# A change to a kernel

A Trainium2 kernel in Tile for eight cores. Each change is traced through the code before it is run; then its result is given, and at the end why.

## The inputs

From the reference program:

~~~python
D_MODEL = 1024
BATCH = 1
SEQ = 256
DEPTH = 2
MOBA_HEADS = 8
MOBA_HEAD_DIM = 64
MOBA_WIDTH = MOBA_HEADS * MOBA_HEAD_DIM
MOBA_BLOCK = 256
MOBA_TOPK = 3
ROPE_THETA = 10000.0
RET_HEADS = 4
RET_QK_DIM = 128
RET_V_DIM = 256
RET_QK_WIDTH = RET_HEADS * RET_QK_DIM
RET_V_WIDTH = RET_HEADS * RET_V_DIM
RET_CHUNK = 256
PEER_N_KEYS = 128
PEER_N_EXPERTS = PEER_N_KEYS * PEER_N_KEYS
PEER_HEADS = 8
PEER_KEY_DIM = 256
PEER_TOPK = 16
PEER_TOKEN_CHUNK = 128
DN_ALPHA = (2.0 * DEPTH) ** 0.25
DN_BETA = (8.0 * DEPTH) ** -0.25
LN_EPS = 1e-5
NEG = -1e30
IN_SIZES = (MOBA_WIDTH, MOBA_WIDTH, MOBA_WIDTH, RET_QK_WIDTH, RET_QK_WIDTH, RET_V_WIDTH, RET_V_WIDTH, D_MODEL, D_MODEL)
IN_WIDTH = sum(IN_SIZES)
SPLIT_POINTS = tuple(int(v) for v in np.cumsum(IN_SIZES)[:-1])
kernel_name = 'hybrid_moba_retnet_peer_deepnorm'
_drawn_inputs = setup_float32
def setup_float32(seed: int = 0) -> dict:
    key = jax.random.key(0)
    ks = jax.random.split(key, 14)
    f32 = jnp.float32
    offsets = np.concatenate([[0], np.cumsum(IN_SIZES)])
    col_scale = np.ones((IN_WIDTH,), np.float32)
    col_scale[offsets[2]:offsets[3]] = DN_BETA
    col_scale[offsets[5]:offsets[6]] = DN_BETA
    x = jax.random.normal(ks[0], (BATCH, SEQ, D_MODEL), f32)
    w_in = jax.random.normal(ks[1], (DEPTH, D_MODEL, IN_WIDTH), f32) * (D_MODEL ** -0.5) * jnp.asarray(col_scale)
    w_moba_out = jax.random.normal(ks[2], (DEPTH, MOBA_WIDTH, D_MODEL), f32) * (MOBA_WIDTH ** -0.5) * DN_BETA
    w_ret_out = jax.random.normal(ks[3], (DEPTH, RET_V_WIDTH, D_MODEL), f32) * (RET_V_WIDTH ** -0.5) * DN_BETA
    w_out = jax.random.normal(ks[4], (DEPTH, D_MODEL, D_MODEL), f32) * (D_MODEL ** -0.5) * DN_BETA
    ln1_g = 1.0 + 0.02 * jax.random.normal(ks[5], (DEPTH, D_MODEL), f32)
    ln1_b = 0.02 * jax.random.normal(ks[6], (DEPTH, D_MODEL), f32)
    peer_w_query = jax.random.normal(ks[7], (DEPTH, D_MODEL, PEER_HEADS * PEER_KEY_DIM), f32) * (D_MODEL ** -0.5)
    peer_sub_keys = jax.random.normal(ks[8], (DEPTH, 2, PEER_N_KEYS, PEER_KEY_DIM // 2), f32) * ((PEER_KEY_DIM // 2) ** -0.5)
    peer_u = jax.random.normal(ks[9], (DEPTH, PEER_N_EXPERTS, D_MODEL), f32) * (D_MODEL ** -0.5)
    peer_v = jax.random.normal(ks[10], (DEPTH, PEER_N_EXPERTS, D_MODEL), f32) * DN_BETA
    ln2_g = 1.0 + 0.02 * jax.random.normal(ks[11], (DEPTH, D_MODEL), f32)
    ln2_b = 0.02 * jax.random.normal(ks[12], (DEPTH, D_MODEL), f32)
    return {'x': x, 'w_in': w_in, 'w_moba_out': w_moba_out, 'w_ret_out': w_ret_out, 'w_out': w_out,
            'ln1_g': ln1_g, 'ln1_b': ln1_b, 'peer_w_query': peer_w_query, 'peer_sub_keys': peer_sub_keys,
            'peer_u': peer_u, 'peer_v': peer_v, 'ln2_g': ln2_g, 'ln2_b': ln2_b}
def setup_float32(seed=0):
    import zlib
    import numpy as np
    out = dict(_drawn_inputs(seed))
    spreads = {}
    factors = {}
    for name, (base, spread) in spreads.items():
        noise = np.random.default_rng([zlib.crc32(name.encode()), seed]).standard_normal(out[name].shape)
        drawn = base * np.exp(spread * noise) if base else spread * noise
        out[name] = __import__('jax').numpy.asarray(drawn.astype(out[name].dtype))
    for name, factor in factors.items():
        out[name] = (out[name] * factor).astype(out[name].dtype)
    return out
def setup_inputs():
    return {k: jnp.asarray(v).astype(jnp.bfloat16) for k, v in setup_float32(0).items()}
~~~

## The kernel

This version passes the check below. Parts that the changes do not touch are left out, as marked.

~~~python
import math
import numpy as np
import ml_dtypes
import concourse.bass as bass
from concourse import mybir
from concourse.kernels.custom_comms import mesh
BF = mybir.dt.bfloat16
F32 = mybir.dt.float32
U16 = mybir.dt.uint16
A = mybir.AluOpType
F = mybir.ActivationFunctionType
X = mybir.AxisListType.X
GROUPS = [list(range(8))]
DEPTH = 2
ALPHA = (2.0 * DEPTH) ** 0.25
EPS = 1e-5
I32 = mybir.dt.int32
CANDS = ((0, 2, 16), (2, 4, 8), (4, 8, 4), (8, 16, 1))
NC = sum((a1 - a0) * n for a0, a1, n in CANDS)
NEG = -1e30
C2 = 0.3755048
K1 = -1.25210483 / C2
K0 = 1.87660024 / C2
def input_shard_spec():
    every = ("core_a", "core_b", "hbm")
    return {"peer_u": (None, every, None), "peer_v": (None, every, None)}
def _tables():
# ... lines 28 to 42 left out
    code = [a * 16 + c for a0, a1, n in CANDS for a in range(a0, a1) for c in range(n)]
    ints = np.concatenate([np.arange(128), np.arange(128), np.array(code)]).astype(np.int32)
    small = np.concatenate([np.eye(128), mask, sel.sum(0)], axis=1).astype(b)
    return dict(rope=tab, decay=decay.reshape(4, 2, 128, 256).transpose(0, 2, 1, 3).reshape(4, 128, 512).astype(np.float32),
                sel=sel.astype(b), small=small, ints=np.tile(ints[None], (128, 1)))
def kernel(tc, ins, outs):
# ... lines 49 to 53 left out
    ET = mybir.EngineType
    with ExitStack() as es:
# ... lines 56 to 62 left out
        def mm():
            return pm.tile([128, 512], F32, name="mm")
        def ut():
            return pu.tile([128, 1024], BF, name="ut")
        small = cp.tile([128, 656], BF, name="small")
        ident, mask, selq = small[:, 0:128], small[:, 128:640], small[:, 640:656]
        onesb = cp.tile([128, 128], BF, name="onesb")
# ... lines 70 to 72 left out
        def after(dma, ins):
            tc.add_manual_dep(dma.ins, ins.ins.name, mybir.DependencyInfo(mybir.DependencyClass.Sync, mybir.DependencyReason.DATA), reason="pace")
        def paced(dma, cost=0.8, gate=None, window=2.5):
            if gate is not None:
                after(dma, gate)
            left = window - cost
            for old, c in reversed(recent):
                left -= c
                if left < 0:
                    after(dma, old)
                    break
            recent.append((dma, cost))
            return dma
        xin = [sp.tile([128, 1024], BF, name=f"xin{t}", tag=("P0", "P1")[t]) for t in range(2)]
        for t in range(2):
            nc.sync.dma_start(out=xin[t][:], in_=ins["x"][0].rearrange("(r h i) d -> h r i d", h=2, i=16)[t])
        W = [dict() for _ in range(DEPTH)]
        def load_mixer(l, load):
            w = W[l]
            wi = ins["w_in"][l]
            def cols(c0, n):
                return wi[:, bass.ds(c0, n)].rearrange("(c p) n -> p c n", p=128)
            a = wp.tile([128, 8, 384], BF, name="wA")
            w["A"] = a
# ... lines 97 to 100 left out
            b = wp.tile([128, 8, 448], BF, name="wB")
# ... lines 102 to 110 left out
        def load_g(l, load):
            wi = ins["w_in"][l]
            g = wp.tile([128, 8, 256], BF, name="wG")
            W[l]["G"] = g
            def cols(c0, n):
                return wi[:, bass.ds(c0, n)].rearrange("(c p) n -> p c n", p=128)
            load(nc.sync.dma_start(out=g[:, :, 0:128], in_=cols(4608 + pid * 128, 128)), 1.4)
            load(nc.sync.dma_start(out=g[:, :, 128:256], in_=cols(5632 + pid * 128, 128)), 1.4)
        def load_outs(l, load):
            w = W[l]
            ro = wp.tile([128, 8, 128], BF, name="wRO")
            w["RO"] = ro
            load(nc.sync.dma_start(out=ro[:], in_=ins["w_ret_out"][l][:, bass.ds(pid * 128, 128)].rearrange("(c p) n -> p c n", p=128)), 1.4)
            mo = wp.tile([128, 8, 128], BF, name="wMO")
            w["MO"] = mo
            for k in range(2):
                load(nc.sync.dma_start(out=mo[k * 64:(k + 1) * 64], in_=ins["w_moba_out"][l][:, bass.ds(pid * 128, 128)].rearrange("(c p) n -> p c n", p=64)))
            if l > 0:
                load_wo(l, load)
        def load_wo(l, load):
            wo = wp.tile([128, 1024], BF, name="wO")
            W[l]["O"] = wo
            load(nc.sync.dma_start(out=wo[:], in_=ins["w_out"][l][bass.ds(pid * 128, 128), :]))
        def load_q(l, gate=None):
            w = W[l]
            wq = wp.tile([128, 8, 256], BF, name="wQ")
            w["Q"] = wq
            for k in range(2):
                paced(nc.sync.dma_start(out=wq[:, 4 * k:4 * k + 4], in_=ins["peer_w_query"][l][k * 512:(k + 1) * 512, bass.ds(pid * 256, 256)].rearrange("(c p) n -> p c n", p=128)), gate=gate if k == 0 else None)
        def load_k(l, load):
            w = W[l]
            sk = wp.tile([128, 2, 128], BF, name="wK")
            w["K"] = sk
            load(nc.sync.dma_start(out=sk[:], in_=ins["peer_sub_keys"][l].rearrange("k p d -> p k d")))
        def load_u(l, k0, k1, gate=None):
            us = W[l].setdefault("U", [])
            for k in range(k0, k1):
                u = up.tile([128, 1024], BF, name="wU")
                us.append(u)
                paced(nc.sync.dma_start(out=u[:], in_=ins["peer_u"][l][k * 128:(k + 1) * 128]), gate=gate if k == k0 else None)
        def load_v(l, k0, k1, gate=None):
            if k0 == 0:
                W[l]["V"] = wp.tile([128, 16, 1024], BF, name="wV")
            for k in range(k0, k1):
                paced(nc.sync.dma_start(out=W[l]["V"][:, k], in_=ins["peer_v"][l][k * 128:(k + 1) * 128]), gate=gate if k == k0 else None)
        def gating(ins_):
            gates = [ins_]
            def load(dma, cost=0.8):
                return paced(dma, cost, gates.pop() if gates else None, 3.3)
            return load
        def free_load(dma, cost=0):
            return dma
        nc.scalar.dma_start(out=small[:, 0:128], in_=tabs["small"][:, 0:128])
        rope = cp.tile([128, 2, 288], F32, name="rope")
        sines = cp.tile([128, 2, 192], F32, name="sines")
        decay = cp.tile([128, 2, 256], F32, name="decay")
        nc.sync.dma_start(out=sines[:].rearrange("p t c -> p (t c)"), in_=tabs["rope"][:, :])
        load_mixer(0, free_load)
        lnrow = cp.tile([64, 128], BF, name="lnrow")
# ... lines 170 to 179 left out
        sel = cp.tile([128, 16], BF, name="sel")
        ints = cp.tile([128, 256 + NC], I32, name="ints")
        iotaj = cp.tile([128, 128, 4], BF, name="iotaj")
        nc.gpsimd.iota(iotaj[:], [[1, 128], [0, 4]], base=0, channel_multiplier=0, allow_small_or_imprecise_dtypes=True)
        iota16 = cp.tile([128, 16, 16], BF, name="iota16")
        nc.gpsimd.iota(iota16[:], [[1, 16], [0, 16]], base=0, channel_multiplier=0, allow_small_or_imprecise_dtypes=True)
        ones = cp.tile([128, 128], F32, name="ones")
        nc.vector.memset(ones[:], 1.0 / 1024.0)
        scrap = cp.tile([128, 2], F32, name="scrap")
        mhalf = cp.tile([128, 2], F32, name="mhalf")
        nc.vector.memset(mhalf[:], -0.5)
        nc.vector.memset(scrap[:, bass.ds(pv % 2, 1)], 0.0)
        def warm(n, rhs):
            ps = mm()
            for _ in range(n):
                nc.tensor.matmul(ps[:, 0:rhs.shape[-1]], ident, rhs, start=True, stop=True)
        mqk_ = cp.tile([128, 2, 256], BF, name="mqk")
        nc.gpsimd.memset(mqk_[64:128], 0.0)
        idle = cp.tile([128, 512], BF, name="idle")
# ... lines 199 to 202 left out
        xc = sp.tile([128, 8, 256], BF, name="xc", tag="ohi")
# ... lines 204 to 211 left out
        ln = cp.tile([128, 64], F32, name="ln")
        xs0 = sp.tile([128, 2, 8, 16], F32, name="xo")
        def late_setup():
            for h in range(2):
                nc.vector.tensor_copy(xs0[:, h], xc[:, :, bass.ds(h * 128 + pv * 16, 16)])
            ps = ut()
            nc.tensor.transpose(ps[:, 0:64], lnrow[:], ident[:64, :64])
            nc.vector.tensor_copy(ln[:], ps[:, 0:64])
            gains = ln[:].rearrange("p (n g) -> p n g", n=2)[:, :, 0:16]
            nc.vector.tensor_scalar(out=gains, in0=gains, scalar1=C2, scalar2=None, op0=A.mult)
        def lnpar(which, l):
            o = which * 16 + l * 8
            return ln[:, o:o + 8]
        def transpose_keys(l):
            ps = ut()
            for k in range(2):
                nc.tensor.transpose(ps[:, k * 128:(k + 1) * 128], W[l]["K"][:, k], ident)
            kt = wp.tile([128, 2, 128], BF, name="wKT")
            W[l]["KT"] = kt
            nc.scalar.copy(kt[:].rearrange("p k e -> p (k e)"), ps[:, 0:256])
        todo = []
        def fill(n, engines="a"):
            for k in range(n):
                if not todo:
                    return
                l, i = todo.pop(0)
                if i == 0:
                    W[l]["UT"] = wp.tile([128, 8, 16, 128], BF, name="wUT")
                ps = ut()
                for c in range(8):
                    nc.tensor.transpose(ps[:, c * 128:(c + 1) * 128], W[l]["U"][i][:, c * 128:(c + 1) * 128], ident)
                src = ps[:].rearrange("p (c e) -> p c e", c=8)
                (nc.vector.tensor_copy if engines[k % len(engines)] == "v" else nc.scalar.copy)(W[l]["UT"][:, :, i], src)
        def allgather(out, in_, pattern, stream):
            mesh.tile_mesh_allgather_device(tc, out, in_, pattern, replica_groups=GROUPS, stream=stream)
        def alltoall(out, in_, stream, pattern=None):
            mesh.tile_mesh_alltoall_device(tc, out, in_, pattern, replica_groups=GROUPS, stream=stream)
        def mixer(l, xt, xall, xs):
            w = W[l]
            vv = sp.tile([128, 2, 320], BF, name="vv")
            sg = sp.tile([128, 2, 128], F32, name="sg")
            t12s = [sp.tile([128, 2, 384], BF, name=f"t12_{t}", tag=f"P{t}") for t in range(2)]
            th = sp.tile([128, 2, 128], F32, name="th", tag="tky0")
            qkT = sp.tile([128, 2, 256], BF, name="qkT")
            mqk = mqk_
            sT = sp.tile([128, 2, 256], BF, name="sT")
            pay = sp.tile([128, 384], BF, name="pay")
            aps, bps = [None] * 2, [None] * 2
            def proj_a(t, o=0, n=384, c0=0, c1=8):
                if o == 0 and c0 == 0:
                    aps[t] = [mm()] * 3
                elif l > 0 and t == 1:
                    aps[t] = aps[t][0:o // 128] + [mm()] * 2
                ps = aps[t][o // 128]
                for c in range(c0, c1):
                    nc.tensor.matmul(ps[:, o:o + n], xt(t, c), w["A"][:, c, o:o + n], start=(c == 0), stop=(c == 7))
            def rope_halves(t):
                am = aps[t][2][:, 256:384].rearrange("p (h s j) -> p h s j", h=2, s=2)
                def halves(i):
                    return t12s[t][:, i, 256:384].rearrange("p (h s j) -> p h s j", h=2, s=2)
                nc.vector.tensor_tensor(out=halves(0), in0=am, in1=rope[:, t, 192:224].unsqueeze(1).unsqueeze(1).to_broadcast([128, 2, 2, 32]), op=A.mult)
                nc.vector.tensor_tensor(out=halves(1)[:, :, ::-1], in0=am,
                                        in1=rope[:, t, 224:288].rearrange("p (s j) -> p s j", s=2).unsqueeze(1).to_broadcast([128, 2, 2, 32]), op=A.mult)
            def rope_pairs(t, b0, b1):
                n = b1 - b0
                ar = aps[t][b0][:, b0 * 128:b1 * 128].rearrange("p (b j s) -> p b j s", b=n, s=2)
                def pairs(i):
                    return t12s[t][:, i, b0 * 128:b1 * 128].rearrange("p (b j s) -> p b j s", b=n, s=2)
                nc.vector.tensor_tensor(out=pairs(0), in0=ar, in1=rope[:, t, 0:64].unsqueeze(1).unsqueeze(3).to_broadcast([128, n, 64, 2]), op=A.mult)
                nc.vector.tensor_tensor(out=pairs(1)[:, :, :, ::-1], in0=ar,
                                        in1=rope[:, t, 64:192].rearrange("p (j s) -> p j s", s=2).unsqueeze(1).to_broadcast([128, n, 64, 2]), op=A.mult)
            def sum_moba(t):
                pm_ = mm()
                for b in range(2):
                    for i in range(2):
                        nc.tensor.matmul(pm_[0:64, b * 128:(b + 1) * 128], t12s[t][:, i, 256 + b * 64:320 + b * 64], ident, start=(i == 0), stop=(i == 1))
                nc.scalar.copy(mqk[0:64, :, t * 128:(t + 1) * 128], pm_[0:64, 0:256].rearrange("p (b r) -> p b r", b=2))
            def sum_ret(t):
                pr = mm()
                for b in range(2):
                    for i in range(2):
                        nc.tensor.matmul(pr[:, b * 128:(b + 1) * 128], t12s[t][:, i, b * 128:(b + 1) * 128], ident, start=(i == 0), stop=(i == 1))
                nc.vector.tensor_copy(qkT[:, :, t * 128:(t + 1) * 128], pr[:, 0:256].rearrange("p (b r) -> p b r", b=2))
            def proj_b(t, o=0, n=448, c0=0, c1=8):
                if o == 0 and c0 == 0:
                    bps[t] = mm()
                for c in range(c0, c1):
                    nc.tensor.matmul(bps[t][:, o:o + n], xt(t, c), w["B"][:, c, o:o + n], start=(c == 0), stop=(c == 7))
            def values(t):
                nc.scalar.copy(vv[:, t], bps[t][:, 0:320])
            def silu_a(t):
                nc.scalar.activation(th[:, t], bps[t][:, 320:448], F.Tanh, scale=0.5)
            def silu_b(t):
                nc.vector.scalar_tensor_tensor(out=sg[:, t], in0=th[:, t], scalar=1.0, in1=bps[t][:, 320:448], op0=A.add, op1=A.mult)
            mS, mp, mz, mdg, mpt, mpT = ([None] * 2 for _ in range(6))
            def scores(t):
                mS[t] = S = mm()
                nc.tensor.matmul(S[:, 0:256], mqk[:, 0, t * 128:(t + 1) * 128], mqk[:, 1, :], start=True, stop=False)
                nc.tensor.matmul(S[:, 0:256], ident, mask[:, t * 256:(t + 1) * 256], start=False, stop=True)
            def expo(t):
                n = 256
                nm = sp.tile([128, 1], F32, name=f"nm{t}")
                nc.vector.tensor_reduce(out=nm[:], in_=mS[t][:, 0:n], axis=X, op=A.max, negate=True)
                mp[t] = sp.tile([128, 256], BF, name=f"p{t}")
                mz[t] = sp.tile([128, 1], F32, name=f"z{t}")
                nc.scalar.activation(mp[t][:, 0:n], mS[t][:, 0:n], F.Exp, bias=nm[:], accum_out=mz[t][:])
            rzs = [None] * 2
            def inverse(t):
                rzs[t] = sp.tile([128, 1], F32, name=f"rz{t}")
                nc.vector.reciprocal(rzs[t][:], mz[t][:])
            def diag(t):
                mdg[t] = sp.tile([128, 128], BF, name=f"dg{t}")
                nc.scalar.activation(mdg[t][:], ident, F.Copy, scale=rzs[t][:])
            def probs(t):
                mpt[t] = pt = mm()
                for k in range(2):
                    nc.tensor.matmul(pt[:, k * 128:(k + 1) * 128], mp[t][:, k * 128:(k + 1) * 128], mdg[t][:], start=True, stop=True)
                mpT[t] = sp.tile([128, 256], BF, name=f"pT{t}")
                nc.scalar.copy(mpT[t][:], pt[:, 0:256])
            def attend(t, py):
                for k in range(2):
                    nc.tensor.matmul(py[0:64, t * 128:(t + 1) * 128], vv[:, k, 256:320], mpT[t][:, k * 128:(k + 1) * 128], start=(k == 0), stop=(k == 1))
                nc.scalar.copy(pay[t * 64:(t + 1) * 64, 256:384], py[0:64, t * 128:(t + 1) * 128])
            def ret_scores():
                sps = mm()
                for m in range(2):
                    nc.tensor.matmul(sps[:, m * 256:(m + 1) * 256], qkT[:, 1, m * 128:(m + 1) * 128], qkT[:, 0, :], start=True, stop=True)
                return sps
            def ret_decay(sps):
                sv = sps[:].rearrange("p (m c) -> p m c", m=2)
                for t in range(2):
                    cs = slice(t * 128, (t + 1) * 128)
                    nc.vector.tensor_tensor(out=sT[:, :, cs], in0=sv[:, :, cs], in1=decay[:, :, cs], op=A.mult)
            mv = sp.tile([128, 2, 2], F32, name="mv")
            yps = [None] * 2
            def ret_y(t):
                yps[t] = yp = mm()
                for m in range(2):
                    nc.tensor.matmul(yp[:, 0:256], sT[:, m, t * 128:(t + 1) * 128], vv[:, m, 0:256], start=(m == 0), stop=(m == 1))
            sts = [None] * 2
            def ret_bn(t):
                sts[t] = sp.tile([128, 6], F32, name=f"st{t}")
                nc.vector.bn_stats(sts[t][:], yps[t][:, 0:256])
            rs = sp.tile([128, 2], F32, name="rs")
            def ret_rs():
                for t in range(2):
                    nc.vector.bn_aggr(mv[:, t], sts[t][:])
                ve = sp.tile([128, 2], F32, name="ve")
                nc.vector.tensor_scalar(out=ve[:], in0=mv[:, :, 1], scalar1=EPS, scalar2=None, op0=A.add)
                nc.gpsimd.tensor_tensor(out=rs[:], in0=ve[:], in1=mhalf[:], op=A.pow)
            def ret_norm():
                yr0s = []
                for t in range(2):
                    yr0 = sp.tile([128, 128], F32, name=f"yr0{t}")
                    yr0s.append(yr0)
                    nc.vector.scalar_tensor_tensor(out=yr0[:], in0=yps[t][:, bass.ds((pv % 2) * 128, 128)], scalar=mv[:, t, 0:1], in1=sg[:, t], op0=A.subtract, op1=A.mult)
                psT = ut()
                for t in range(2):
                    yr = sp.tile([128, 128], BF, name=f"yr{t}")
                    nc.vector.tensor_scalar(out=yr[:], in0=yr0s[t][:], scalar1=rs[:, t:t + 1], scalar2=0.5, op0=A.mult, op1=A.mult)
                    nc.tensor.transpose(psT[:, t * 128:(t + 1) * 128], yr[:], ident)
                return nc.vector.tensor_copy(pay[:, 0:256], psT[:, 0:256])
            gp = [None]
            def gate(b, c0=0, c1=8):
                if b == 0 and c0 == 0:
                    gp[0] = mm()
                last = None
                for c in range(c0, c1):
                    last = nc.tensor.matmul(gp[0][:, b * 256:(b + 1) * 256], w["G"][:, c, b * 128:(b + 1) * 128], xall(c), start=(c == 0), stop=(c == 7))
                return last
            if l == 0:
                for b in range(2):
                    for t in range(2):
                        proj_a(t, b * 128, 128)
                        rope_pairs(t, b, b + 1)
                    warm(9, ident)
                for t in range(2):
                    proj_a(t, 256, 128)
                    rope_halves(t)
                for t in range(2):
                    sum_ret(t)
                for t in range(2):
                    sum_moba(t)
                proj_b(0, 0, 320)
                values(0)
                sps = ret_scores()
                proj_b(1, 0, 320)
                values(1)
                ret_decay(sps)
                scores(0)
                scores(1)
                expo(0)
                expo(1)
                ret_y(0)
                ret_y(1)
                proj_b(0, 320, 128)
                silu_a(0)
                proj_b(1, 320, 128)
                gate(0, 0, 2)
                ret_bn(0)
                inverse(0)
                diag(0)
                silu_a(1)
                ret_bn(1)
                inverse(1)
                diag(1)
                ret_rs()
                silu_b(0)
                silu_b(1)
                probs(0)
                probs(1)
                gate(0, 2, 4)
            else:
                proj_a(0, c1=6)
                yield
                proj_a(0, c0=6)
                rope_pairs(0, 0, 2)
                yield
                sum_ret(0)
                proj_b(0)
                yield
                rope_halves(0)
                sum_moba(0)
                values(0)
                silu_a(0)
                proj_a(1, 0, 128)
                rope_pairs(1, 0, 1)
                proj_a(1, 128, 128)
                rope_pairs(1, 1, 2)
                silu_b(0)
                proj_a(1, 256, 128)
                sum_ret(1)
                rope_halves(1)
                proj_b(1, 0, 320, c1=4)
                sps = ret_scores()
                sum_moba(1)
                proj_b(1, 0, 320, c0=4)
                scores(0)
                scores(1)
                values(1)
                ret_decay(sps)
                expo(0)
                expo(1)
                ret_y(0)
                ret_y(1)
                proj_b(1, 320, 128)
                gate(0, 0, 4)
                silu_a(1)
                ret_bn(0)
                inverse(0)
                diag(0)
                ret_bn(1)
                inverse(1)
                diag(1)
                ret_rs()
                silu_b(1)
                probs(0)
                probs(1)
            attend(0, mm())
            attend(1, mm())
            sent = ret_norm()
            ag = sp.tile([128, 8, 384], BF, name="agy", tag="G")
            allgather(ag[:], pay[:], "R p f -> S p R f", "a")
            if l == 0:
                paced(nc.sync.dma_start(out=sel[:], in_=tabs["sel"][bass.ds(pid, 1)].rearrange("o p c -> p (o c)")), 0.1, sent)
                load_wo(0, paced)
                load_u(0, 0, 4)
            else:
                load_u(l, 9, 12, sent)
                load_q(l)
            if l > 0:
                fill(1, "v")
            gate(0, 4, 8)
            gate(1)
            if l == 0:
                late_setup()
            transpose_keys(l)
            xa = sp.tile([128, 2, 8, 16], F32, name="xa")
            nc.vector.tensor_scalar(out=xa[:], in0=xs[:], scalar1=ALPHA, scalar2=None, op0=A.mult)
            if l == 0:
                warm(5, small[:, 128:640])
            tg = sp.tile([128, 512], F32, name="tg", tag="wsend")
            nc.scalar.activation(tg[:], gp[0][:], F.Tanh, scale=0.5)
            if l > 0:
                fill(2, "av")
            ba = [mm(), mm()]
            for R in range(8):
                for t in range(2):
                    nc.tensor.matmul(ba[t][:, 0:128], w["MO"][t * 64:(t + 1) * 64, R], ag[t * 64:(t + 1) * 64, R, 256:384], start=(R == 0), stop=(R == 7))
            br = [mm(), mm()]
            for t in range(2):
                for R in range(8):
                    nc.tensor.matmul(br[t][:, 0:128], w["RO"][:, R], ag[:, R, t * 128:(t + 1) * 128], start=(R == 0), stop=(R == 7))
            g12 = sp.tile([128, 512], F32, name="g12", tag="wrecv0")
            g1, g2 = g12[:, 0:256], g12[:, 256:512]
            mg = sp.tile([128, 2, 8, 16], BF, name="mg")
            for t in range(2):
                cs = slice(t * 128, (t + 1) * 128)
                nc.vector.scalar_tensor_tensor(out=g1[:, cs], in0=tg[:, cs], scalar=1.0, in1=ba[t][:, 0:128], op0=A.add, op1=A.mult)
            for t in range(2):
                cs = slice(t * 128, (t + 1) * 128)
                nc.vector.scalar_tensor_tensor(out=g2[:, cs], in0=tg[:, 256 + t * 128:384 + t * 128], scalar=1.0, in1=br[t][:, 0:128], op0=A.add, op1=A.mult)
                nc.vector.tensor_tensor(out=mg[:, t].rearrange("p r i -> p (r i)"), in0=g1[:, cs], in1=g2[:, cs], op=A.add)
            ms = sp.tile([128, 2, 1024], BF, name="ms", tag="wsend")
            mr = sp.tile([128, 2, 1024], BF, name="mr", tag="wrecv1")
            for p in range(2):
                for n0, n1, copy in (((0, 512, nc.scalar.copy), (512, 1024, nc.vector.tensor_copy)),
                                     ((0, 512, nc.scalar.copy), (512, 768, nc.vector.tensor_copy), (768, 1024, nc.scalar.copy)))[p]:
                    op = mm()
                    nc.tensor.matmul(op[:, 0:n1 - n0], mg[:, p].rearrange("p r i -> p (r i)"), w["O"][:, n0:n1], start=True, stop=True)
                    got = copy(ms[:, p, n0:n1], op[:, 0:n1 - n0])
                alltoall(mr[:, p], ms[:, p], "bc"[p], "R (S q) n -> S (R q) n")
            if l == 0:
                load_u(0, 4, 9, got)
                load_q(0)
                load_u(0, 9, 10)
            else:
                load_u(l, 12, 16, got)
            fill(3, "vaa") if l else fill(4, "va")
            zt = sp.tile([128, 2, 8, 16], F32, name="zt")
            def fetch(p):
                mx = mm()
                for c in range(8):
                    got = nc.tensor.matmul(mx[:, c * 16:c * 16 + 16], mr[:, p, c * 128:(c + 1) * 128], selq, start=True, stop=True)
                nc.vector.scalar_tensor_tensor(out=zt[:, p].rearrange("p c i -> p (c i)"), in0=mx[:, 0:128], scalar=0.5, in1=xa[:, p].rearrange("p c i -> p (c i)"), op0=A.mult, op1=A.add)
                return got
            yield zt, fetch
        def layernorm(z, H, gi, bi, l, x, hi, tag, between, fetch=None):
            n = 16 * H
            def bi_(a):
                return a.unsqueeze(2).to_broadcast([128, H, 8, 16])
            def bc_(a):
                return a.unsqueeze(1).unsqueeze(3).to_broadcast([128, H, 8, 16])
            sq = sp.tile([128, H, 8, 16], BF, name="lnsq" + tag)
            part = sp.tile([128, H, 16], F32, name="lnpart" + tag)
            for h in range(H):
                got = fetch(h) if fetch else None
                nc.scalar.activation(sq[:, h], z[:, h], F.Square)
                nc.vector.tensor_reduce(out=part[:, h], in_=z[:, h].rearrange("p c i -> p i c"), axis=X, op=A.add)
            if H == 2:
                nc.scalar.activation(scrap[:], mhalf[:], F.Gelu_apprx_tanh)
            yield
            sps = mm()
            m = sps[:, 0:n].rearrange("p (h i) -> p h i", h=H)
            e2 = sps[:, 32:32 + n].rearrange("p (h i) -> p h i", h=H)
            nc.tensor.matmul(sps[:, 0:n], ones[:], part[:].rearrange("p h i -> p (h i)"), start=True, stop=True)
            for c in range(8):
                nc.tensor.matmul(sps[:, 32:32 + n], onesb, sq[:, :, c, :], start=(c == 0), stop=(c == 7))
            v = sp.tile([128, H, 16], F32, name="lnv" + tag)
            y = sp.tile([128, H, 16], F32, name="lny" + tag)
            a = sp.tile([128, H, 16], F32, name="lna" + tag)
            d = sp.tile([128, H, 8, 16], F32, name="lnd" + tag)
            nc.vector.tensor_copy(a[:], m)
            nc.vector.tensor_tensor(out=y[:], in0=a[:], in1=a[:], op=A.mult)
            nc.vector.tensor_tensor(out=d[:], in0=z, in1=bi_(a[:]), op=A.subtract)
            nc.vector.scalar_tensor_tensor(out=v[:], in0=e2, scalar=EPS, in1=y[:], op0=A.add, op1=A.subtract)
            nc.vector.tensor_scalar(out=y[:].bitcast(I32), in0=v[:].bitcast(I32), scalar1=-0.5, scalar2=float(0x5f3759df), op0=A.mult, op1=A.add)
            nc.vector.tensor_tensor(out=a[:], in0=y[:], in1=y[:], op=A.mult)
            nc.vector.tensor_tensor(out=a[:], in0=a[:], in1=v[:], op=A.mult)
            nc.gpsimd.tensor_tensor(out=d[:], in0=d[:], in1=bc_(lnpar(gi, l)), op=A.mult)
            nc.vector.scalar_tensor_tensor(out=a[:], in0=a[:], scalar=K1, in1=a[:], op0=A.add, op1=A.mult)
            nc.vector.scalar_tensor_tensor(out=y[:], in0=a[:], scalar=K0, in1=y[:], op0=A.add, op1=A.mult)
            nc.vector.tensor_tensor(out=d[:], in0=d[:], in1=bi_(y[:]), op=A.mult)
            nc.vector.tensor_tensor(out=hi, in0=d[:], in1=bc_(lnpar(bi, l)), op=A.add)
            yield
            between()
            yield nc.vector.tensor_tensor(out=x, in0=d[:], in1=bc_(lnpar(bi, l)), op=A.add)
        def topk(l, p, Ss, pays):
            ky = sp.tile([128, 256], F32, name=f"tky{p}")
            k2 = sp.tile([128, 2, 128], F32, name=f"tk2{p}")
            v = sp.tile([128, 2, 16], F32, name=f"tv{p}")
            nc.vector.scalar_tensor_tensor(out=ky[:].bitcast(I32), in0=Ss[p][:, 0:256].bitcast(I32), scalar=-128, in1=ints[:, 0:256], op0=A.bitwise_and, op1=A.bitwise_or)
            yield
# ... lines 585 to 592 left out
            cd = sp.tile([128, NC], F32, name=f"tcd{p}")
# ... lines 594 to 601 left out
            ixi = sp.tile([128, 2, 16], I32, name=f"tixi{p}")
            fin = sp.tile([128, 16], F32, name=f"tfin{p}")
            c2 = sp.tile([128, NC], F32, name=f"tc2{p}")
            nc.vector.max(fin[:, 0:8], cd[:])
            nf = sp.tile([128, 1], F32, name=f"tnf{p}")
            nc.vector.tensor_scalar(out=ixi[:].rearrange("p s k -> p (s k)"), in0=v[:].rearrange("p s k -> p (s k)").bitcast(I32), scalar1=127, scalar2=None, op0=A.bitwise_and)
            ixb = sp.tile([128, 2, 16], BF, name=f"tixb{p}")
# ... lines 609 to 612 left out
            ixr = sp.tile([128, 2, 16, 16], BF, name=f"tixr{p}")
# ... lines 614 to 617 left out
            abi = sp.tile([128, 2, 16], I32, name=f"tabi{p}")
            nc.vector.tensor_scalar(out=abi[:, 0], in0=fin[:].bitcast(I32), scalar1=4, scalar2=15, op0=A.logical_shift_right, op1=A.bitwise_and)
            nc.vector.tensor_scalar(out=abi[:, 1], in0=fin[:].bitcast(I32), scalar1=15, scalar2=None, op0=A.bitwise_and)
            ab = sp.tile([128, 2, 16], BF, name=f"tab{p}")
            ex = sp.tile([128, 16], F32, name=f"tex{p}")
            zs = sp.tile([128, 1], F32, name=f"tzs{p}")
            ta = sp.tile([128, 16], F32, name=f"tta{p}")
            nc.scalar.activation(ta[:], fin[:], F.Tanh, bias=nf[:], scale=0.5)
            yield
            nc.vector.tensor_copy(ab[:], abi[:])
            yield
            pay = sp.tile([128, 16, 3], BF, name=f"tpay{p}")
            eq = sp.tile([128, 2, 16, 16], BF, name=f"teq{p}")
            nc.vector.tensor_tensor(out=eq[:], in0=ab[:].unsqueeze(2).to_broadcast([128, 2, 16, 16]),
                                    in1=iota16[:].unsqueeze(1).to_broadcast([128, 2, 16, 16]), op=A.is_equal)
            yield
            nc.vector.tensor_tensor(out=eq[:], in0=eq[:], in1=ixr[:], op=A.mult)
            nc.vector.tensor_scalar(out=ex[:], in0=ta[:], scalar1=-1.0, scalar2=1.0, op0=A.mult, op1=A.add)
            yield
            nc.vector.reciprocal(ex[:], ex[:])
            rz = sp.tile([128, 1], F32, name=f"trz{p}")
            nc.vector.scalar_tensor_tensor(out=ex[:], in0=ta[:], scalar=1.0, in1=ex[:], op0=A.add, op1=A.mult, accum_out=zs[:])
            with nc.allow_low_precision("integers below 128 are exact in bf16"):
                nc.vector.tensor_reduce(out=pay[:, :, 0:2].rearrange("p k s -> p s k"), in_=eq[:].rearrange("p s a k -> p s k a"), axis=X, op=A.add)
            nc.vector.reciprocal(rz[:], zs[:])
            got = nc.vector.tensor_scalar(out=pay[:, :, 2], in0=ex[:], scalar1=rz[:], scalar2=None, op0=A.mult)
            ai = sp.tile([128, 8, 16, 3], BF, name=f"tai{p}")
            allgather(ai[:].rearrange("p h k s -> p h (k s)"), pay[:].rearrange("p k s -> p (k s)"), "R p f -> S p R f", "bd"[p])
            pays[p] = ai
            if p == 1 and l + 1 < DEPTH:
                load_mixer(l + 1, gating(got))
            yield
        def peer(l, zt, finish, following=None):
            w = W[l]
            zt, fetch = zt
            x = sp.tile([128, 2, 8, 16], F32, name="xs")
            hi = sp.tile([128, 2, 8, 16], BF, name="xhi")
            lo = sp.tile([128, 2, 8, 16], BF, name="xlo")
            xh = sp.tile([128, 8, 2, 8, 16], BF, name="xh")
            xl = sp.tile([128, 8, 2, 8, 16], BF, name="xl", tag="P0")
            def send(out, in_, stream):
                allgather(out[:].rearrange("p r h c i -> p r (h c i)"), in_[:].rearrange("p h c i -> p (h c i)"), "R p f -> S p R f", stream)
            norm = layernorm(zt[:], 2, 0, 1, l, x[:], hi[:], "a", lambda: send(xh, hi, "a"), fetch)
            next(norm)
            warm(2, small[:, 128:640])
            next(norm)
            fill(2)
            warm(1, small[:, 128:640])
            fill(2)
            warm(1, small[:, 128:640])
            fill(1)
            next(norm)
            lo_ = nc.vector.tensor_tensor(out=lo[:], in0=x[:], in1=hi[:], op=A.subtract)
            send(xl, lo, "c")
            if l == 0:
                paced(nc.sync.dma_start(out=ints[:], in_=tabs["ints"][:, :]), 0.5, lo_)
                load_u(0, 10, 16)
                load_v(0, 0, 16)
            xa = sp.tile([128, 2, 8, 16], F32, name="xa")
            nc.vector.tensor_scalar(out=xa[:], in0=x[:], scalar1=ALPHA, scalar2=None, op0=A.mult)
            warm(2, hi[:].rearrange("p h c i -> p (h c i)"))
            fill(1, "v")
            qh = sp.tile([128, 2, 2, 128], BF, name="qh")
            ql = sp.tile([128, 2, 2, 128], BF, name="ql")
            qps = [[mm(), mm()] for _ in range(2)]
            G = sp.tile([128, 16, 256], BF, name="G")
            def query(p, k, src, first):
                for c in range(8):
                    ins_ = nc.tensor.matmul(qps[p][k][:, 0:128], w["Q"][:, c, k * 128:(k + 1) * 128], src[:, :, p, c, :],
                                            start=(first and c == 0), stop=(not first and c == 7))
                return ins_
            def split_hi(p, k):
                nc.scalar.copy(qh[:, k, p], qps[p][k][:, 0:128])
            def split_lo(p, k):
                nc.vector.tensor_tensor(out=ql[:, k, p], in0=qps[p][k][:, 0:128], in1=qh[:, k, p], op=A.subtract)
            def search(p):
                S = mm()
                for k in range(2):
                    for i, src in enumerate((qh, ql)):
                        nc.tensor.matmul(S[:, k * 128:(k + 1) * 128], src[:, k, p], w["KT"][:, k], start=(i == 0), stop=(i == 1))
                return S
            hps = [None]
            pend = []
            def flush():
                while pend:
                    i, hp = pend.pop(0)
                    nc.scalar.activation(G[:, i - 1:i + 1].rearrange("p a l -> p (a l)"), hp[:], F.Gelu_apprx_tanh)
            def hidden(i):
                if i % 2 == 0:
                    hps[0] = mm()
                hp = hps[0]
                o = (i % 2) * 256
                for c in range(8):
                    nc.tensor.matmul(hp[:, o:o + 256], w["UT"][:, c, i], xh[:, :, :, c, :], start=(c == 0), stop=(c == 7))
                if i % 2 == 1:
                    pend.append((i, hp))
            query(0, 0, xh, True)
            query(0, 1, xh, True)
            ins_ = query(1, 0, xh, True)
            if l > 0:
                load_v(l, 0, 8, ins_)
            for k in range(2):
                query(0, k, xl, False)
                split_hi(0, k)
                split_lo(0, k)
            query(1, 1, xh, True)
            Ss = [search(0), None]
            query(1, 0, xl, False)
            query(1, 1, xl, False)
            pays = [None, None]
            tops = [topk(l, p, Ss, pays) for p in range(2)]
            def steps(g, n):
                for _ in range(n):
                    if next(g, 0) == 0:
                        return False
                return True
            for k in range(2):
                split_hi(1, k)
            hidden(0)
            if l == 0:
                fill(1)
            steps(tops[0], 4)
            split_lo(1, 0)
            hidden(1)
            flush()
            steps(tops[0], 3)
            split_lo(1, 1)
            early = 7 if l else 6
            for i in range(2, early):
                if l == 0 and i > 2:
                    fill(1)
                steps(tops[0], 99)
                hidden(i)
                if i == 2:
                    Ss[1] = search(1)
                if i >= 5:
                    flush()
            steps(tops[1], 2)
            wrs = [None] * 2
            def spread(p):
                ai = pays[p]
                kp = mm()
                for s in range(3):
                    nc.tensor.matmul(kp[:, s * 16:(s + 1) * 16], ai[:, :, :, s].rearrange("p h k -> p (h k)"), sel[:], start=True, stop=True)
                ijg = sp.tile([128, 3, 16], BF, name=f"ijg{p}")
                got = nc.vector.tensor_copy(ijg[:].rearrange("p s q -> p (s q)"), kp[:, 0:48])
                if l > 0 and p == 0:
                    load_v(l, 8, 12, got)
                ohj = sp.tile([128, 4, 128, 4], BF, name="ohj")
                ohi = sp.tile([128, 4, 128, 4], BF, name="ohi")
                ws = sp.tile([128, 128, 16], BF, name="wsend")
                def onehots(b):
                    def bq(s):
                        return ijg[:, s, 4 * b:4 * b + 4].unsqueeze(1).to_broadcast([128, 128, 4])
                    nc.vector.tensor_tensor(out=ohi[:, b], in0=iotaj[:], in1=bq(0), op=A.is_equal)
                    nc.vector.tensor_tensor(out=ohj[:, b], in0=iotaj[:], in1=bq(1), op=A.is_equal)
                    nc.vector.tensor_tensor(out=ohi[:, b], in0=ohi[:, b], in1=bq(2), op=A.mult)
                def product(b):
                    wpz = mm()
                    for q in range(4):
                        nc.tensor.matmul(wpz[:, q * 128:(q + 1) * 128], ohj[:, b, :, q], ohi[:, b, :, q], start=True, stop=True)
                    got = nc.scalar.copy(ws[:, :, 4 * b:4 * b + 4].rearrange("p i q -> p q i"), wpz[:].rearrange("p (q i) -> p q i", q=4))
                    if b == 3:
                        wr = sp.tile([128, 8, 16, 16], BF, name=f"wrecv{p}")
                        alltoall(wr[:].rearrange("p r i q -> p r (i q)"), ws[:].rearrange("p (s i) q -> p s (i q)", s=8), "ac"[p])
                        wrs[p] = wr
                        if p == 0 and l > 0:
                            load_v(l, 12, 16, got)
                        if p == 1 and l + 1 < DEPTH:
                            load_g(l + 1, gating(got))
                            load_u(l + 1, 0, 6)
                            todo.extend((l + 1, i) for i in range(16))
                return onehots, product
            onehots, product = spread(0)
            onehots(0)
            hidden(early)
            if l == 0:
                fill(1)
            else:
                onehots(1)
                hidden(early + 1)
            product(0)
            flush()
            for b in range(1, 4):
                if l == 0 or b > 1:
                    onehots(b)
                if b < 3:
                    hidden(early + b + (l > 0))
                    if l == 0 and b == 1:
                        fill(1)
                product(b)
                if b != 2:
# ... lines 810 to 813 left out
            xo = sp.tile([128, 2, 8, 16], F32, name="xo")
            hio = sp.tile([128, 2, 16, 8], BF, name="hio")
            rc2 = sp.tile([128, 2, 1024], BF, name="rc", tag="xh")
            Ps = []
            def gated(p, k0=0, k1=4):
                if k0 == 0:
                    Ps.append(sp.tile([128, 16, 128], BF, name=f"P{p}"))
                P = Ps[p]
                for i4 in range(k0, k1):
                    sl = slice(i4 * 4, i4 * 4 + 4)
                    nc.vector.tensor_tensor(out=P[:, sl].rearrange("p i (r q) -> p i r q", r=8), in0=gv[:, sl, :, p, :],
                                            in1=wrs[p][:, :, sl, :].rearrange("p r i q -> p i r q"), op=A.mult)
            for i in range(done, 16):
                hidden(i)
                if l == 0 and i == 13:
                    flush()
                    gated(0, 0, 2)
                    onehots, product = spread(1)
                    onehots(0)
                if l == 0 and i == 14:
                    gated(0, 2, 3)
                    onehots(1)
            if l == 0:
                product(0)
                onehots(2)
            flush()
            gated(0, 3 if l == 0 else 0, 4)
            if l == 0:
                onehots(3)
            def reduce_(p):
                rc = rc2[:, p]
                fp = mm()
                for c in range(8):
                    first = nc.tensor.matmul(fp[:, c * 16:c * 16 + 16], rc[:, c * 128:(c + 1) * 128], selq, start=True, stop=True)
                zp = sp.tile([128, 1, 8, 16], F32, name=f"zp{p}")
                nc.vector.tensor_tensor(out=zp[:, 0].rearrange("p c i -> p (c i)"), in0=fp[:, 0:128], in1=xa[:, p].rearrange("p c i -> p (c i)"), op=A.add)
                norm = layernorm(zp[:], 1, 2, 3, l, xo[:, p:p + 1], hio[:, p:p + 1].rearrange("p h i c -> p h c i"), f"b{p}", lambda: finish(p, hio))
                next(norm)
                yield first
                yield from norm
            ob2 = sp.tile([128, 2, 1024], BF, name="ob")
            spots = {(0, 10): 0, (0, 13): 1, (1, 0): 2, (1, 3): 3} if l else {(0, 2): 1, (0, 6): 2, (0, 10): 3}
            red = None
            for p in range(2):
                if p == 1:
                    gated(1)
                    if l + 1 < DEPTH:
                        nc.scalar.activation(scrap[:], mhalf[:], F.Exp)
                ob = ob2[:, p]
                for n, (n0, n1) in enumerate((((0, 512), (512, 1024)), ((0, 512), (512, 768), (768, 1024)))[p]):
                    op = mm()
                    for i in range(16):
                        if p == 0 and l > 0 and (n, i) == (0, 4):
                            onehots, product = spread(1)
                            onehots(0)
                        if p == 0 and (n, i) in spots:
                            b = spots[n, i]
                            if l > 0 and b < 3:
                                onehots(b + 1)
                            product(b)
                        if p == 1 and (n, i) == (0, 11):
                            red = reduce_(0)
                            next(red)
                        if p == 1 and (n, i) == (1, 0):
                            next(red)
                        if l == 0 and p == 1 and (n, i) == (2, 8):
                            next(red)
                        nc.tensor.matmul(op[:, 0:n1 - n0], Ps[p][:, i], w["V"][:, i, n0:n1], start=(i == 0), stop=(i == 15))
                    nc.scalar.copy(ob[:, n0:n1], op[:, 0:n1 - n0])
                    if p == 1:
                        alltoall(rc2[:, p, n0:n1], ob[:, n0:n1], "bdb"[n], "R (S q) n -> S (R q) n")
                if p == 0:
                    alltoall(rc2[:, p], ob, "d", "R (S q) n -> S (R q) n")
            mix = None
            if l + 1 < DEPTH:
                mix = following(xo)
                next(mix)
                red = reduce_(1)
                next(red)
                next(mix)
                fill(1)
                next(red)
                next(mix)
                fill(3, "ava")
                gate = next(red)
            else:
                next(red)
                red = reduce_(1)
                next(red)
                warm(2, small[:, 128:640])
                next(red)
                warm(6, small[:, 128:640])
                gate = next(red)
            if mix:
                load_u(l + 1, 6, 9, gate)
                load = gating(None)
                load_k(l + 1, load)
                load_outs(l + 1, load)
            return mix
        xgs, fos = [], []
        fas = []
        def next_x(p, hio):
            if p == 0:
                xgs.append(sp.tile([128, 2, 128, 8], BF, name="xg", tag="ohj"))
            xg = xgs[0][:, p]
            allgather(xg.rearrange("p (r i) c -> p r (i c)", r=8), hio[:, p].rearrange("p i c -> p (i c)"), "R p f -> S p R f", "ac"[p])
        def output(p, hio):
            if p == 0:
                fas.append(wp.tile([16, 2, 8, 1024], BF, name="fa", tag="wUT"))
                fos.append(sp.tile([16, 2, 1024], BF, name="fo", tag="ohi"))
            fo, fa = fos[0][:, p], fas[0]
            for k in range(2):
                f = ut()
                for c in range(4):
                    nc.tensor.transpose(f[0:16, c * 128:(c + 1) * 128], hio[:, p, :, 4 * k + c], ident)
                (nc.scalar.copy if k == 0 else nc.vector.tensor_copy)(fo[:, k * 512:(k + 1) * 512], f[0:16, 0:512])
            allgather(fa[:, p], fo, "R p f -> S p R f", "ac"[p])
            nc.sync.dma_start(out=outs[0][0].rearrange("(r h i) d -> h i r d", h=2, i=16)[p], in_=fa[:, p])
        todo.extend((0, i) for i in range(16))
        def later(xo):
            return mixer(1, lambda t, c: xgs[0][:, t, :, c], lambda c: xgs[0][:, :, :, c], xo)
        mix = mixer(0, lambda t, c: xc[:, c, t * 128:(t + 1) * 128], lambda c: xc[:, c, :], xs0)
        mix = peer(0, next(mix), next_x, later)
        peer(1, next(mix), output)
~~~

## The check

Each version is built for the chip and then run in the instruction-level simulator with its race detector on. The run must end, and the outputs must be finite and agree with the reference within bounds. A version can fail by a data race, a semaphore race, a deadlock, NaN or inf, wrong values, a read of memory that it has not written, or a refusal by the build. The simulator fills memory that was never written with NaN and refuses most reads of bytes that still belong to an earlier tile. Tile gives a tile its slot at its first write; tiles of one tag take their slots in the order in which the code first writes them, while other ready work may be reordered; a deadlock over slots is found when the kernel is built. The race detector takes semaphore waits and drains, with what follows from them, as order. Queue order serves between TensorE's matmuls and transposes, except in the row-tile case below; on another engine it does not order a compute instruction's write after an earlier compute instruction's read, whatever the distance. It also counts as data races, when nothing orders them, two engines on one PSUM bank and 32-partition quadrant, reads included; two matmuls from different row tiles of one tiling mode into one bank and quadrant; and two Pool instructions in which different Q7 cores both read or both write the same 16 partitions, the cores being counted from each operand's start partition. A wait on an engine's compute instruction covers its earlier compute instructions. Most reads of SBUF or PSUM bytes last written under another tensor's name are refused, padding included.

## Change 1, to the kernel above

~~~diff
--- before.py
+++ after.py
@@ -422,9 +422,9 @@
                 probs(1)
                 gate(0, 2, 4)
             else:
-                proj_a(0, c1=6)
+                proj_a(0, c1=4)
                 yield
-                proj_a(0, c0=6)
+                proj_a(0, c0=4)
                 rope_pairs(0, 0, 2)
                 yield
                 sum_ret(0)
@@ -524,10 +524,9 @@
             if l == 0:
                 load_u(0, 4, 9, got)
                 load_q(0)
-                load_u(0, 9, 10)
             else:
                 load_u(l, 12, 16, got)
-            fill(3, "vaa") if l else fill(4, "va")
+            fill(3, "vaa")
             zt = sp.tile([128, 2, 8, 16], F32, name="zt")
             def fetch(p):
                 mx = mm()
@@ -671,7 +670,7 @@
             send(xl, lo, "c")
             if l == 0:
                 paced(nc.sync.dma_start(out=ints[:], in_=tabs["ints"][:, :]), 0.5, lo_)
-                load_u(0, 10, 16)
+                load_u(0, 9, 16)
                 load_v(0, 0, 16)
             xa = sp.tile([128, 2, 8, 16], F32, name="xa")
             nc.vector.tensor_scalar(out=xa[:], in0=x[:], scalar1=ALPHA, scalar2=None, op0=A.mult)
@@ -744,7 +743,7 @@
             split_lo(1, 1)
             early = 7 if l else 6
             for i in range(2, early):
-                if l == 0 and i > 2:
+                if l == 0:
                     fill(1)
                 steps(tops[0], 99)
                 hidden(i)
@@ -887,14 +886,14 @@
             mix = None
             if l + 1 < DEPTH:
                 mix = following(xo)
+                fill(1)
                 next(mix)
                 red = reduce_(1)
                 next(red)
                 next(mix)
-                fill(1)
                 next(red)
                 next(mix)
-                fill(3, "ava")
+                fill(2)
                 gate = next(red)
             else:
                 next(red)
~~~

### Trace

1. The diff, hunk by hunk.
- Mixer, layer 1: `proj_a(0, c1=6)` / `c0=6` become 4. This moves two matmuls of the `aps[0]` accumulation across a yield; wA chunks 4 and 5 are involved.
- Mixer tail: `load_u(0, 9, 10)` goes, and `fill(4, "va")` for layer 0 becomes `fill(3, "vaa")`, so both layers now fill 3. Tags wU and wUT, the `ut` PSUM tiles and the list `todo` are touched.
- Peer, layer 0: `load_u(0, 10, 16)` becomes `load_u(0, 9, 16)`.
- Early loop: `if l == 0 and i > 2` becomes `if l == 0`, one more layer 0 fill.
- Peer end, layer 0 only: `fill(1)` moves ahead of the first `next(mix)`, and `fill(3, "ava")` becomes `fill(2)`.

2. The split of `proj_a`. First call: `o == 0 and c0 == 0`, so `aps[0] = [mm()] * 3` and c = 0..3 run, with start at c=0 and no stop. Second call: c0=4 skips the new `mm()`; the `elif` asks t == 1 and is false. c = 4..7 then go to the same tile, with stop at c=7. Does anything clear the bits in between? Between the calls stand the matmuls of `reduce_(1)` into `fp = mm()`, a different live tile. Each [128, 512] fp32 tile is a whole 2 KiB bank, and the Trainium skill's PSUM page confines the clear to the bank holding the output. The partial sum survives. `rope_pairs(0, 0, 2)` still follows c=7.

3. Does `proj_a(0, c1=4)` have its input? `xt` reads `xgs[0]`, appended by `next_x(0, hio)` inside the third `next(red)` at (2, 8) of the p=1 loop, ahead of `mix = following(xo)`. This is closed.

4. Layer 0 expert rows, run by hand. `todo` starts with (0,0)..(0,15). Loads by the mixer tail: `load_u(0, 0, 4)` and `load_u(0, 4, 9)`, so U holds 0..8. `fill(3, "vaa")` pops 0, 1, 2. In the peer, `fill(2)`, `fill(2)`, `fill(1)` pop 3..7. Then `load_u(0, 9, 16)` appends U[9..15]. `fill(1, "v")` pops 8. After `hidden(0)`, `fill(1)` pops 9. The loop i = 2, 3, 4, 5 pops 10, 11, 12, 13. After `hidden(6)` one pops 14, and b == 1 pops 15. The sum is 3+5+1+1+4+1+1 = 16. Each U index exists in the list when popped, and each `hidden(i)` in the loop reads an i already filled. Layer 0 closes.

5. Could wU slots lock in layer 0? The buffer count of `up` is in a left-out line. Before the change, ten U tiles had been requested before the first fill; now nine have. By the second batch eight are popped, so at most eight remain live. A waiting load needs the earlier transposes, whose own U rows come first in load order. The DMA of U[9] follows `ints`, which is gated on `lo_`; neither depends on a transpose of row 9. No cycle shows.

6. The moved `fill(1)` at the end of `peer(0)`. Is (1, 0) queued by then? `todo.extend((l + 1, i) for i in range(16))` runs in `product(3)` of `spread(1)`, which is spot (0, 10) of p=0. `load_u(1, 0, 6)` precedes it. The fill pops (1, 0), creates the new wUT tile and transposes U[0]. Layer 0's last reader of the old wUT, `hidden(15)`, stands before the p loop in the code, so the slot can be released. The copy runs on ScalarE from `ut`. No race: Tile tracks this dependency.

7. Layer 1 rows, the same count. The end of `peer(0)` now gives `fill(1)` + `fill(2)` = 3, rows 0..2 (before: 1 + 3 = 4, rows 0..3). In mixer 1: `fill(1, "v")` pops 3; `fill(2, "av")` pops 4, 5; `fill(3, "vaa")` pops 6, 7, 8. This last number did not rise for layer 1: the old expression also gave 3 when `l` was nonzero. In peer 1: 2 + 2 + 1 pop 9..13, and `fill(1, "v")` pops 14. Sum: 3+1+2+3+5+1 = 15. Before the change it was 4+1+2+3+5+1 = 16, exactly the list.

8. Does another fill reach row 15 in layer 1? The fill after `hidden(0)` is under `if l == 0`. The loop fill is under `if l == 0`, so the hunk that widened it adds nothing here. The fill after `hidden(early)` and the one at b == 1 are under `l == 0` too. The block with `fill(2)` at the end is under `l + 1 < DEPTH`, false at l = 1. Lines 810 to 813 are left out; the old count had emptied `todo` before them in both layers, so nothing there was needed to complete the rows. On the printed lines, (1, 15) stays in `todo` when the program ends.

9. Who reads that row? `hidden(15)` through `for i in range(done, 16)` (where `done` is set is left out, but each expert row must have its `G[:, i]`). It runs `nc.tensor.matmul(hp[:, o:o + 256], w["UT"][:, c, i], ...)` for c = 0..7, so it takes `W[1]["UT"][:, c, 15]` as stationary operand. The only writer of that slice is the copy in `fill` for i = 15: `W[l]["UT"][:, :, i]`. Per partition, 128 bf16 in each of eight c blocks were never written under this tile. If wUT's slot is layer 0's, these bytes belong to the earlier wUT tile, and the read is refused. If the slot is fresh, they are unwritten NaN. Either way it is a read of bytes not written under this name.

10. The remaining place, wU in layer 1: at `load_u(1, 12, 16)` six rows are popped, so ten are requested and not yet popped, no more than the ten requested at once in the old layer 0. U[1][15] is loaded but has no reader; nothing after it needs its slot.

11. Weighing. The `proj_a` split, the layer 0 reload and the moved fill all hold. The fault is the count in layer 1: 15 fills for 16 rows, independent of schedule. It is met when `hidden(15)` of the second layer reads `wUT` row 15, ahead of any NaN or wrong value in the output. Forecast: a read of memory that was not written or still holds the earlier tile's data.

Verdict before the run: it reads memory that it has not written, or goes out of bounds (chance of passing: 3 in 100).

### Result

The version read memory that it had not written, or went out of bounds.

~~~text
concourse.bass_interp.WorkerFailure: Worker process crashed during simulation: 1 (exit code 1), 2 (exit code 1), 3 (exit code 1), 4 (exit code 1), 5 (exit code 1), 6 (exit code 1), 7 (exit code 1), 8 (exit code 1)
Worker 1 raised RuntimeError: Attempt to read data for sbuf tensor wUT_1523 (id: 176) accessed memory that's potentially conflicting with
- wUT_593 (line 239, id: 80)
(The other workers' errors are in this exception's `raised`, and on stderr.)
~~~

## Trying a fix

Steps 7 to 9 found this: reader `wUT_1523` is the layer 1 tile, whose row 15 no `fill` writes, and `wUT_593` is layer 0's tile in that slot. One more layer 1 pop is needed; the shortened `fill(2)` is the line that lost it.

~~~diff
--- before.py
+++ after.py
@@ -894,5 +894,5 @@
                 next(red)
                 next(mix)
-                fill(2)
+                fill(3, "ava")
                 gate = next(red)
             else:
~~~

The end of `peer(0)` now pops 1 + 3 rows, so layer 1 counts 4 + 1 + 2 + 3 + 5 + 1 = 16 and row 15 is written before `hidden(15)`. The four early rows lie within the six that `load_u(l + 1, 0, 6)` loads. Left over are the earlier `fill(1)`, the split `proj_a` and the later layer 0 load, none of which has run to the end; slot order of `ut` and `wU` is a small risk. Chance of passing: 91 in 100.

The patched version passed the check.

The pass confirms that one more layer 1 pop at the end of `peer(0)` completes the sixteen rows. It cures the fault but gives up the shortened `fill(2)`; that line is `fill(3, "ava")` again. The moved `fill(1)`, the split `proj_a` and the layer 0 hunks, the widened loop fill included, ran only together, so none is proven alone. The patched version was not run on a chip. No other printed place needs mending.

## Why change 1 failed

The deciding rule is the check's refusal to read bytes last written under another tensor's name. Before the change, the fills reached by layer 1 popped exactly its sixteen queued rows, so row 15 was written ahead of `hidden(15)`; that count was the only protection.

A chip would be harmed (not run): by the code, row 15 would multiply by layer 0's transposed expert rows, and the wrong `G` row would enter the output.

The trace in hindsight. The forecast was right. Steps 7 to 9 decided it, and they hold. The layer 0 count recounts as 3+5+1+1+4+1+1 = 16, and step 10's ten wU rows requested and not yet popped as 16 less 6.

Step 9 left open a fresh slot with NaN or a reused one; the message settles it as reused. Step 8 rested on left-out lines 810 to 813 and step 9 on the unseen `done`; the message agrees with both readings. Step 5 could not see the buffer count of `up`; the patched version, with the same layer 0 loads, passed, so no build deadlock arose there.

To carry over. When fills that drain a work list are moved or resized, recount the pops for each layer separately against the entries queued: a fill added under `l == 0` before layer 1's rows are queued does not replace one taken from layer 1's list.
